# A change to a kernel

A Trainium2 kernel in Tile. Each change is traced through the code before it is run; then its result is given, and at the end why.

## The inputs

From the reference program:

~~~python
D_MODEL = 1024
BATCH = 1
SEQ = 256
DEPTH = 2
D_FF = ((8 * D_MODEL // 3 + 127) // 128) * 128
FFN_HALF = 0.5
N_SUB = 3
ML_HEADS = 4
ML_QK = D_MODEL // 2
ML_V = D_MODEL
ML_DK = ML_QK // ML_HEADS
ML_DV = ML_V // ML_HEADS
ML_CHUNK = 64
ML_IN = 2 * ML_QK + 2 * ML_V + 2 * ML_HEADS
MB_EXPAND = 2
MB_DI = MB_EXPAND * D_MODEL
MB_HEADDIM = 64
MB_HEADS = MB_DI // MB_HEADDIM
MB_GROUPS = 4
MB_HPG = MB_HEADS // MB_GROUPS
MB_STATE = 128
MB_CONV = 4
MB_CHUNK = 128
MB_CONV_DIM = MB_DI + 2 * MB_GROUPS * MB_STATE
MB_IN = 2 * MB_DI + 2 * MB_GROUPS * MB_STATE + MB_HEADS
N_MLSTM_LAYERS = (DEPTH + 1) // 2
N_MAMBA_LAYERS = DEPTH // 2
EPS = 1e-6
DEPTH_2 = 1
N_HEADS = 8
HEAD_DIM = 128
ATTN_WIDTH = N_HEADS * HEAD_DIM
CONV_WIDTH = 1024
CONV_K = 3
MOBA_BLOCK = 256
MOBA_TOPK = 3
Q_CHUNK = 8
N_BUCKETS = 32
MAX_DISTANCE = 128
IN_COLS = sum(IN_WIDTHS)
IN_OFFSETS = tuple(int(o) for o in np.cumsum(IN_WIDTHS)[:-1])
_drawn_inputs = setup_inputs
def setup_inputs(seed=0):
    out = dict(first_inputs(seed))
    for name, value in second_inputs(seed + 1).items():
        if name != "x":
            out[name + "_2"] = value
    return out
def setup_inputs(seed=0):
    import zlib
    import numpy as np
    out = dict(_drawn_inputs(seed))
    spreads = {}
    factors = {'mb_conv_b': 8.0, 'mb_D': 2.84, 'norm_g_2': 4.108, 'rel_bias_2': 14.412}
    for name, (base, spread) in spreads.items():
        noise = np.random.default_rng([zlib.crc32(name.encode()), seed]).standard_normal(out[name].shape)
        drawn = base * np.exp(spread * noise) if base else spread * noise
        out[name] = __import__('jax').numpy.asarray(drawn.astype(out[name].dtype))
    for name, factor in factors.items():
        out[name] = (out[name] * factor).astype(out[name].dtype)
    return out
~~~

## The kernel

This version passes the check below. Parts that the changes do not touch are left out, as marked.

~~~python
import math
from contextlib import ExitStack
import numpy as np
import concourse.bass as bass
import concourse.tile as tile
from concourse import mybir
from concourse._compat import with_exitstack
F32 = mybir.dt.float32
F32R = mybir.dt.float32r
AF = mybir.ActivationFunctionType
OP = mybir.AluOpType
PSUM = bass.MemoryType.PSUM
D = 1024
S = 256
KT = D // 128
D_FF = 2816
EPS = 1e-6
RAW_BUFS = 5
HL_BUFS = 6
AHEAD = 4
def bcast(row, n):
    return bass.AP(tensor=row.tensor, offset=row.offset, ap=[[0, 128], [1, n]])
class Stream:
    def __init__(self, nc, raw_pool, hl_pool):
        self.nc, self.raw_pool, self.hl_pool = nc, raw_pool, hl_pool
        self.pattern, self.turn = ("AV",), 0
        self.entries = []
        self.dma = self.cur = self.cur_unit = 0
        self.n_split = self.taken = self.freed = self.units = 0
        self.raws, self.hl, self.free_set = {}, {}, set()
    def add_w(self, src, a, b):
        n = a * b // 1024
        self.entries.append(("w", n, src, a, b))
        self.units += n
    def add_ada(self, src, a, b, info):
        self.entries.append(("ada", info, src, a, b))
    def add_call(self, fn):
        self.entries.append(("call", fn, None, 0, 0))
    def pump_dma(self):
        while self.dma < len(self.entries) and self.dma < self.cur + RAW_BUFS:
            kind, _, src, a, b = self.entries[self.dma]
            if kind != "call":
                raw = self.raw_pool.tile([128, 2048], F32, name="raw")
                self.nc.sync.dma_start(raw[:, :a * b].rearrange("p (a b) -> p a b", a=a), src)
                self.raws[self.dma] = raw
            self.dma += 1
    def step(self):
        if self.cur >= len(self.entries):
            return False
        kind, what, _, a, b = self.entries[self.cur]
        nc = self.nc
        self.pump_dma()
        if kind == "call":
            self.cur += 1
            what()
            return True
        raw = self.raws[self.cur]
        if kind == "ada":
            what[0](what, raw[:, :a * b].rearrange("p (a b) -> p a b", a=a))
            self.next_entry()
            return True
        if self.n_split - HL_BUFS >= self.freed:
            return False
        au = a // what
        hi = self.hl_pool.tile([128, 1024], F32R, name="hi")
        lo = self.hl_pool.tile([128, 1024], F32R, name="lo")
        cc = slice(1024 * self.cur_unit, 1024 * (self.cur_unit + 1))
        who = self.pattern[self.turn % len(self.pattern)]
        self.turn += 1
        if who[0] == "A":
            nc.scalar.copy(hi, raw[:, cc])
        else:
            nc.vector.tensor_copy(hi, raw[:, cc])
        (nc.vector if who[1] == "V" else nc.gpsimd).tensor_sub(lo, raw[:, cc], hi)
        self.hl[self.n_split] = tuple(t.rearrange("p (a b) -> p a b", a=au) for t in (hi, lo))
        self.n_split += 1
        self.cur_unit += 1
        if self.cur_unit == what:
            self.cur_unit = 0
            self.next_entry()
        return True
    def next_entry(self):
        self.raws.pop(self.cur)
        self.cur += 1
        self.pump_dma()
    def ahead(self, n=AHEAD):
        while self.n_split < self.taken + n:
            if not self.step():
                break
    def take(self, n=1):
        u = self.taken
        self.taken += n
        return list(range(u, u + n))
    def get(self, u):
        while self.n_split <= u:
            assert self.step(), (u, self.n_split, self.freed)
        return self.hl[u]
    def done(self, u):
        self.hl.pop(u)
        self.free_set.add(u)
        while self.freed in self.free_set:
            self.free_set.remove(self.freed)
            self.freed += 1
@with_exitstack
def tile_blocks(ctx: ExitStack, tc, x, c, ada_w, ada_b, norm_pre, norm_post, ffn_w1, ffn_w3, ffn_w2,
                ml_w_in, ml_b_gate, ml_norm_w, ml_w_out, mb_w_in, mb_conv_w, mb_conv_b, mb_dt_bias,
                mb_A_log, mb_D, mb_norm_w, mb_w_out, c_2, norm_g_2, w_ada_2, b_ada_2, w_in_2, conv_w_2,
                w_o_attn_2, w_o_conv_2, w_out_2, rel_bias_2, final_g_2, consts, out, sub0=0, n_sub=7):
    nc = tc.nc
    V, A, P, T = nc.vector, nc.scalar, nc.gpsimd, nc.tensor
    AX = mybir.AxisListType.X
    cst = ctx.enter_context(tc.tile_pool(name="cst", bufs=1))
    raw_pool = ctx.enter_context(tc.tile_pool(name="raw", bufs=RAW_BUFS))
    hl_pool = ctx.enter_context(tc.tile_pool(name="hl", bufs=HL_BUFS))
    top = ctx.enter_context(tc.tile_pool(name="top", bufs=3))
    small = ctx.enter_context(tc.tile_pool(name="small", bufs=4))
    psum = ctx.enter_context(tc.tile_pool(name="psum", bufs=4, space=PSUM))
    ctx.enter_context(tc.manual_schedule())
    mod_ctx = ExitStack()
    mod = mod_ctx.enter_context(tc.tile_pool(name="mod", bufs=1))
    acc = mod.tile([128, 3 * D], F32, name="acc")
    X = cst.tile([128, 2, D], F32, name="X")
    XH = cst.tile([128, KT, S], F32R, name="XH")
    XL = cst.tile([128, KT, S], F32R, name="XL")
    cC = cst.tile([128, 416], F32, name="cC")
    ident, tri, negm = cC[:, 0:128], cC[:, 128:256], cC[:, 256:384]
    ones = cst.tile([128, 128], F32, name="ones")
    eps = cst.tile([128, 1], F32, name="eps")
    colT = cst.tile([128, 120], F32, name="colT")
    nwT = colT[:, 104:120]
    convT = cst.tile([128, 120], F32, name="convT")
    isel = cst.tile([128, 32], F32R, name="isel")
    cs = cst.tile([128, 16], F32, name="cs")
    junk = cst.tile([128, 512], mybir.dt.bfloat16, name="junk")
    def pa(shape):
        return psum.tile(shape, F32, name="pa")
    def scr_tile():
        return top.tile([128, D], F32, name="scr")
    bg, queue = [], []
    def later(k, fn):
        queue.append([k, fn])
    def run():
        for e in list(queue):
            e[0] -= 1
            if e[0] <= 0:
                queue.remove(e)
                e[1]()
        if bg:
            try:
                next(bg[0])
            except StopIteration:
                bg.pop(0)
    def flush():
        while queue:
            queue.pop(0)[1]()
    def finish(gen=None):
        flush()
        while bg and (gen is None or gen in bg):
            run()
        flush()
    def mac(info, raw):
        _, n, k0, col, width = info
        assert owner[0] == n
        for kk in range(raw.shape[1]):
            k = k0 + kk + (8 if n == 6 else 0)
            for h in range(0, width, 1024):
                dst = acc[:, col + h:col + h + 1024]
                V.scalar_tensor_tensor(dst, raw[:, kk, h:h + 1024], cs[:, k:k + 1], dst, op0=OP.mult, op1=OP.add)
    st = Stream(nc, raw_pool, hl_pool)
    def ada_src(n):
        if n < 6:
            i, s = divmod(n, 3)
            return ada_w[i][:, s * 3 * D:(s + 1) * 3 * D], ada_b[i:i + 1, s * 3 * D:(s + 1) * 3 * D]
        return w_ada_2[0], b_ada_2[0:1, :]
    def ada_entries(n):
        w, _ = ada_src(n)
        o = [(w[k * 128:(k + 1) * 128, 0:2 * D].rearrange("(k p) n -> p k n", p=128), 1, 2 * D,
              (mac, n, k, 0, 2 * D)) for k in range(KT)]
        o += [(w[k * 128:(k + 2) * 128, 2 * D:3 * D].rearrange("(k p) n -> p k n", p=128), 2, D,
               (mac, n, k, 2 * D, D)) for k in range(0, KT, 2)]
        return o
    owner = [None]
    def acc_init(n):
        if n < n_sub:
            owner[0] = n
            P.memset(acc, 0.0)
            nc.sync.dma_start(acc[0:1, :], ada_src(n)[1])
    Gs, ABs = {}, {}
    def ada_cols(n):
        p = pa([128, 512])
        for j in range(16):
            T.matmul(p[:, j:j + 96], acc[:, j * 128:(j + 1) * 128], ones[:, 0:96], start=True, stop=True)
        g = colT[:, 16 + 8 * n:24 + 8 * n] if n < 6 else colT[:, 64:72]
        AB = ABs[n] = cst.tile([128, 16], F32, name="AB", bufs=2)
        V.scalar_tensor_tensor(AB[:, 0:8], p[:, 8:16], 1.0, g, op0=OP.add, op1=OP.mult)
        V.tensor_copy(AB[:, 8:16], p[:, 0:8])
    def ada_gate(n):
        G = Gs[n] = cst.tile([128, D], F32, name="G", bufs=2)
        if n < 6:
            nc.sync.dma_start(G, bcast(norm_post[n // 3, n % 3], D))
        for h in range(2):
            p = pa([128, 512])
            T.matmul(p, ones, acc[:, 2 * D + h * 512:2 * D + (h + 1) * 512], start=True, stop=True)
            gs = G[:, h * 512:(h + 1) * 512]
            if n < 6:
                V.scalar_tensor_tensor(gs, p, 1.0 if n % 3 == 1 else 0.5, gs, op0=OP.mult, op1=OP.mult)
            else:
                A.copy(gs, p)
    def reduce_mod(n):
        ada_cols(n)
        ada_gate(n)
        acc_init(n + 1)
    def rows(w, k0, nk, c0, n):
        return w[k0 * 128:(k0 + nk) * 128, c0:c0 + n].rearrange("(k p) n -> p k n", p=128), nk, n
    def grp(w, c0, n):
        if n == 512:
            return [rows(w, 0, 4, c0, 512), rows(w, 4, 4, c0, 512)]
        return [rows(w, 0, 8, c0, n)]
    def plan_ffn(i, j):
        w1, w3, w2 = ffn_w1[i, j], ffn_w3[i, j], ffn_w2[i, j]
        ps = []
        for g in range(6):
            n = 512 if g < 5 else 256
            ps += grp(w1, g * 512, n) + grp(w3, g * 512, n)
            if g:
                ps += [rows(w2, 4 * (g - 1) + 2 * h, 2, 0, D) for h in range(2)]
        return ps + [rows(w2, 20, 2, 0, D)]
    def plan_ml():
        w = ml_w_in[0]
        ps = grp(w, 1024, 512) + grp(w, 1536, 512) + grp(w, 2952, 128)
        for c0 in (0, 512, 2048, 2560):
            ps += grp(w, c0, 512)
        return ps + [rows(ml_w_out[0], 2 * k, 2, 0, D) for k in range(4)]
    def plan_mb():
        w, wo = mb_w_in[0], mb_w_out[0]
        z = lambda g: grp(w, 512 * g, 512)
        o = lambda g: [rows(wo, 4 * g + 2 * h, 2, 0, D) for h in range(2)]
        ps = z(0) + grp(w, 5024, 128) + grp(w, 4096, 512) + grp(w, 4608, 512)
        for g in range(4):
            ps += grp(w, 2048 + 512 * g, 512)
        return ps + z(1) + z(2) + z(3) + o(0) + o(1) + o(2) + o(3)
    def plan_hy():
        w = w_in_2[0]
        c = lambda i, j: grp(w, 1024 * i + 512 * j, 512)
        ps = c(2, 0) + c(2, 1) + c(0, 0) + c(1, 0) + c(0, 1) + c(1, 1)
        for j in range(2):
            ps += c(5, j) + c(6, j) + c(4, j) + c(7, j)
        ps += c(3, 0) + c(3, 1)
        for j in range(2):
            ps += c(8, j) + grp(w_o_attn_2[0], 512 * j, 512) + c(9, j) + grp(w_o_conv_2[0], 512 * j, 512)
        return ps + [rows(w_out_2[0], 2 * k, 2, 0, D) for k in range(4)]
    plans = [lambda: plan_ffn(0, 0), plan_ml, lambda: plan_ffn(0, 1), lambda: plan_ffn(1, 0),
             plan_mb, lambda: plan_ffn(1, 1), plan_hy]
    subs = {n: plans[n]() for n in range(sub0, n_sub)}
    e0 = ada_entries(sub0)
    for e in e0[:8]:
        st.add_ada(*e)
    extra, base = {}, 0
    for n in range(sub0, n_sub):
        ln = len(subs[n])
        if n == sub0:
            for q in range(4):
                extra.setdefault(4 + 2 * q, []).append(e0[8 + q])
            def gate_0():
                ada_gate(sub0)
                acc_init(sub0 + 1)
            extra.setdefault(13, []).append(gate_0)
        if n + 1 < n_sub:
            lo, hi = (13 if n == sub0 else 2), ln - 6
            at = np.linspace(lo, hi, 12)
            if n == 4:
                at = list(range(14, 26))
            for q, e in zip(at, ada_entries(n + 1)):
                extra.setdefault(base + int(q), []).append(e)
            extra.setdefault(base + ln - 4, []).append(lambda n=n: reduce_mod(n + 1))
        base += ln
    at = 0
    for n in range(sub0, n_sub):
        for p in subs[n]:
            st.add_w(*p)
            for e in extra.get(at, []):
                if callable(e):
                    st.add_call(e)
                else:
                    st.add_ada(*e)
            at += 1
    nc.sync.dma_start(X, x[0].rearrange("(t p) d -> p t d", p=128))
    with tc.tile_pool(name="rowc", bufs=1) as rc:
        crow = rc.tile([120, 128], F32, name="crow")
        crow2 = rc.tile([120, 128], F32, name="crow2")
        def load_rows(t, r0, src):
            n = math.prod(src.shape) // 128
            nc.scalar.dma_start(t[r0:r0 + n, :], bass.AP(tensor=src.tensor, offset=src.offset,
                                                         ap=[[128, n], [1, 128]]))
        for r0, src in ((0, c), (8, c_2), (16, norm_pre), (64, norm_g_2), (72, conv_w_2), (96, ml_norm_w), (104, mb_norm_w)):
            load_rows(crow, r0, src)
        nc.scalar.dma_start(cC, consts[:, 0:416])
        for r0, src in ((0, mb_conv_w), (96, mb_conv_b)):
            load_rows(crow2, r0, src)
        acc_init(sub0)
        V.memset(ones, 1.0)
        V.memset(eps, EPS)
        pc = pa([128, 512])
        T.transpose(pc[:, :120], crow, ident[:120, :120])
        T.transpose(pc[:, 128:248], crow2, ident[:120, :120])
        V.tensor_copy(colT, pc[:, :120])
        V.tensor_copy(convT, pc[:, 128:248])
        V.tensor_copy(isel, cC[:, 384:416])
        A.activation(cs, colT[:, 0:16], AF.Silu)
    def table(func):
        t = small.tile([128, 1], F32, name="tbl", bufs=1)
        A.activation(t, ones[:, 0:1], func)
    def rstd(ss, scale):
        A.activation(ss[:, 1:2], ss[:, 0:1], AF.Sqrt, scale=scale, bias=eps)
        V.reciprocal(ss[:, 1:2], ss[:, 1:2])
    halves = (slice(0, 512), slice(512, 1024))
    def rms(srcs, between=None):
        ss = small.tile([128, 4], F32, name="ss")
        for h in range(2):
            A.activation(junk, srcs[h], AF.Square, accum_out=ss[:, h:h + 1])
            if between is not None:
                between(h)
        V.tensor_add(ss[:, 2:3], ss[:, 0:1], ss[:, 1:2])
        rstd(ss[:, 2:4], 1.0 / D)
        return ss[:, 3:4]
    def post(tok, py, n):
        yg = scr_tile()
        def mul(h):
            hh = halves[1 - h]
            V.tensor_mul(yg[:, hh], py[1 - h], Gs[n][:, hh])
        r = rms(py, mul)
        for hh in halves:
            V.scalar_tensor_tensor(X[:, tok, hh], yg[:, hh], r, X[:, tok, hh], op0=OP.mult, op1=OP.add)
    def pre_scale(tok):
        xn = scr_tile()
        r = rms([X[:, tok, hh] for hh in halves])
        for hh in halves:
            V.tensor_scalar(xn[:, hh], X[:, tok, hh], r, None, op0=OP.mult)
        return xn
    def pre_tr(tok, xn, AB):
        hf = scr_tile()
        t0 = tok * 128
        ps = []
        for q in range(2):
            p = pa([128, 4, 128])
            ps.append(p)
            for k in range(4):
                kk = 4 * q + k
                T.transpose(p[:, k, :], xn[:, kk * 128:(kk + 1) * 128], ident)
        for k in range(4):
            for q in range(2):
                kk = 4 * q + k
                o, a, b = hf[:, kk * 128:(kk + 1) * 128], AB[:, kk:kk + 1], AB[:, 8 + kk:9 + kk]
                if q == 0:
                    A.activation(o, ps[q][:, k, :], AF.Identity, scale=a, bias=b)
                else:
                    V.tensor_scalar(o, ps[q][:, k, :], a, b, op0=OP.mult, op1=OP.add)
        for q in range(2):
            h = hf[:, halves[q]].rearrange("p (k t) -> p k t", k=4)
            kk = slice(4 * q, 4 * q + 4)
            o = XH[:, kk, t0:t0 + 128]
            if q == 0:
                V.tensor_copy(o, h)
            else:
                A.copy(o, h)
            V.tensor_sub(XL[:, kk, t0:t0 + 128], h, o)
    class Tail:
        def __init__(self, n):
            self.n, self.xn = n, {}
        def begin(self):
            table(AF.Sqrt)
            st.pattern = ("AP",)
        def y(self, tok, py):
            post(tok, py, self.n)
            if self.n + 1 < n_sub:
                self.xn[tok] = pre_scale(tok)
                if tok:
                    table(AF.Silu)
        def first(self):
            if self.n + 1 < n_sub:
                pre_tr(0, self.xn[0], ABs[self.n + 1])
        def second(self):
            pre_tr(1, self.xn[1], ABs[self.n + 1])
            st.pattern = ("AV",)
    def proj_t(n, xh, xl, evac):
        ps, nct, kk = {}, n // 128, 0
        while kk < KT:
            u, = st.take()
            hi, lo = st.get(u)
            nk = hi.shape[1]
            for ct in range(nct):
                if kk == 0:
                    ps[ct] = pa([128, S])
                cc = slice(ct * 128, (ct + 1) * 128)
                for k in range(nk):
                    x1, x2 = xh[:, kk + k], xl[:, kk + k]
                    last = kk + k == KT - 1
                    T.matmul(ps[ct], hi[:, k, cc], x1, start=(kk + k == 0), stop=False)
                    T.matmul(ps[ct], hi[:, k, cc], x2, start=False, stop=False)
                    T.matmul(ps[ct], lo[:, k, cc], x1, start=False, stop=last)
                if kk + nk == KT:
                    evac(ct, ps[ct])
                if ct + 1 == nct:
                    st.done(u)
                if nct == 1 or ct == nct // 2 - 1 or ct + 1 == nct:
                    st.ahead()
                    run()
            kk += nk
    def unit_b(hi, lo, xh, xl, k0, ps, tok):
        nk = hi.shape[1]
        tt = slice(tok * 128, (tok + 1) * 128)
        for k in range(nk):
            kk = k0 + k
            T.matmul(ps, xh[:, kk, tt], hi[:, k], start=(kk == 0), stop=False)
            T.matmul(ps, xh[:, kk, tt], lo[:, k], start=False, stop=False)
            T.matmul(ps, xl[:, kk, tt], hi[:, k], start=False, stop=(kk == KT - 1))
    def group_b(xh, xl, evac, between=None):
        us = st.take(4)
        if between is not None:
            for tok in range(2):
                ps = pa([128, 512])
                for i, u in enumerate(us):
                    hi, lo = st.get(u)
                    unit_b(hi, lo, xh, xl, 2 * i, ps, tok)
                    if tok:
                        st.done(u)
                    if tok or i > 1:
                        st.ahead()
                evac(tok, ps)
                if tok == 0:
                    between()
            return
        ps = [pa([128, 512]) for _ in range(2)]
        for i, u in enumerate(us):
            hi, lo = st.get(u)
            for tok in range(2):
                unit_b(hi, lo, xh, xl, 2 * i, ps[tok], tok)
                if i == 3:
                    evac(tok, ps[tok])
                if tok:
                    st.done(u)
                st.ahead()
                run()
    def unit_wide(u, gh, gl, k, py, tok, first, last):
        hi, lo = st.get(u)
        tt = slice(tok * 128, (tok + 1) * 128)
        for a, b, f, l in ((gh, hi, first, False), (gh, lo, False, False), (gl, hi, False, last)):
            for h in range(2):
                hh = slice(h * 512, (h + 1) * 512)
                T.matmul(py[tok][h], a[:, k, tt], b[:, 0, hh], start=f, stop=l)
    def wide(n, gh, gl, py, first):
        for k, u in enumerate(st.take(n)):
            for tok in range(2):
                unit_wide(u, gh, gl, k, py, tok, first and k == 0, False)
                if tok:
                    st.done(u)
                st.ahead()
                run()
    def wide_end(parts, py, tail):
        finish()
        us = [(u, gh, gl, k) for gh, gl, ks in parts for k, u in zip(ks, st.take(len(ks)))]
        tail.begin()
        for tok in range(2):
            for i, (u, gh, gl, k) in enumerate(us):
                if tok and i == 3:
                    tail.first()
                unit_wide(u, gh, gl, k, py, tok, False, i == len(us) - 1)
                if tok:
                    st.done(u)
                    st.ahead()
            tail.y(tok, py[tok])
    def y_pool(es):
        pool = es.enter_context(tc.tile_pool(name="psy", bufs=4, space=PSUM))
        return lambda: pool.tile([128, 512], F32, name="py")
    def transpose_split(src, gh, gl, p):
        for k in range(4):
            T.transpose(p[:, k], src[:, 128 * k:128 * k + 128], ident)
        A.copy(gh, p)
        V.tensor_sub(gl, p, gh)
    def split_later(g, gh, gl, k=1):
        later(k, lambda: A.copy(gh, g))
        later(k + 1, lambda: P.tensor_sub(gl, g, gh))
    def ffn(tail, between):
        with ExitStack() as es:
            work = es.enter_context(tc.tile_pool(name="ffn", bufs=2))
            py_tile = y_pool(es)
            py, prev = {}, None
            for g in range(6):
                n = 512 if g < 5 else 256
                sil = work.tile([128, 4, S], F32, name="sil")
                gf = work.tile([128, 4, S], F32, name="gf")
                gh = work.tile([128, 4, S], F32R, name="gh")
                gl = work.tile([128, 4, S], F32R, name="gl")
                if g == 0:
                    flat = lambda t: t.rearrange("p (t c) s -> p t (c s)", t=2)
                    sb, gb = flat(sil), flat(gf)
                    group_b(XH, XL, lambda tok, p: A.activation(sb[:, tok], p, AF.Silu), between)
                    group_b(XH, XL, lambda tok, p: V.tensor_mul(gb[:, tok], p, sb[:, tok]))
                    def transposes(gb, gh, gl):
                        yield
                        for tok in range(2):
                            p = py_tile().rearrange("p (k t) -> p k t", k=4)
                            tt = slice(128 * tok, 128 * tok + 128)
                            transpose_split(gb[:, tok], gh[:, :, tt], gl[:, :, tt], p)
                            yield
                    bg.append(transposes(gb, gh, gl))
                else:
                    def e1(ct, p):
                        A.activation(sil[:, ct], p, AF.Silu)
                    def e3(ct, p):
                        V.tensor_mul(gf[:, ct], p, sil[:, ct])
                        split_later(gf[:, ct], gh[:, ct], gl[:, ct])
                    proj_t(n, XH, XL, e1)
                    proj_t(n, XH, XL, e3)
                    if g == 1:
                        finish()
                        py = {t: [py_tile(), py_tile()] for t in range(2)}
                    if g < 5:
                        wide(4, *prev, py, g == 1)
                    else:
                        wide(2, *prev, py, False)
                        wide_end([(*prev, (2, 3)), (gh, gl, (0, 1))], py, tail)
                prev = (gh, gl)
    def log1p_exp(dst, e, shape):
        z = small.tile(shape, F32, name="lz", bufs=1)
        z2 = small.tile(shape, F32, name="lz2", bufs=1)
        V.tensor_scalar(z, e, 2.0, None, op0=OP.add)
        V.reciprocal(z, z)
        V.tensor_mul(z, z, e)
        V.tensor_mul(z2, z, z)
        V.tensor_scalar(dst, z2, 1.0 / 17.0, None, op0=OP.mult)
        for k in range(15, 1, -2):
            V.scalar_tensor_tensor(dst, dst, 1.0 / k, z2, op0=OP.add, op1=OP.mult)
        V.scalar_tensor_tensor(dst, dst, 1.0, z, op0=OP.add, op1=OP.mult)
        V.tensor_scalar(dst, dst, 2.0, None, op0=OP.mult)
    def mlstm(tail, between):
        with ExitStack() as es:
            wk = es.enter_context(tc.tile_pool(name="ml", bufs=1))
            py_tile = y_pool(es)
            NUM = wk.tile([128, 2, 4, 260], F32, name="NUM")
            SO = wk.tile([128, 2, D], F32, name="SO")
            bgt = wk.tile([128, 8], F32, name="bgt")
            FL = wk.tile([128, 2, 4], F32, name="FL")
            gh = wk.tile([128, KT, S], F32R, name="gh")
            gl = wk.tile([128, KT, S], F32R, name="gl")
            ready = set()
            nc.sync.dma_start(bgt, bcast(ml_b_gate[0], 8))
            with tc.tile_pool(name="mlc", bufs=1) as wc:
                V1 = wc.tile([128, 2, 4, 260], F32, name="V1")
                Q = wc.tile([128, 4, S], F32, name="Q")
                K = wc.tile([128, 4, S], F32, name="K")
                gT = wc.tile([128, S], F32, name="gT")
                P.memset(V1[:, :, :, 256:257], 1.0)
                for g in range(2):
                    group_b(XH, XL, lambda tok, p: A.copy(V1[:, tok, 2 * g:2 * g + 2, 0:256],
                                                          p.rearrange("p (h d) -> p h d", h=2)),
                            between if g == 0 else None)
                proj_t(128, XH, XL, lambda ct, p: A.copy(gT, p))
                def core():
                    t4 = lambda name: wc.tile([128, 2, 4], F32, name=name)
                    gt = wc.tile([128, 2, 8], F32, name="gt")
                    lf, tn, B, u, M = (t4(n) for n in ("lf", "tn", "B", "u", "M"))
                    r = wc.tile([128, 4], F32, name="r")
# ... lines 564 to 584 left out
                    def bc_rows(v):
                        ps = [py_tile().rearrange("p (h t) -> p h t", h=4) for _ in range(2)]
                        for t in range(2):
                            for h in range(4):
                                T.matmul(ps[t][:, h], v[:, t, h:h + 1].to_broadcast([128, 128]), ident,
                                         start=True, stop=True)
                        return ps
# ... lines 592 to 623 left out
                    yield
                    while "qk" not in ready:
                        yield
                    ps = {}
# ... lines 628 to 648 left out
                def norm(hp, tiles):
                    hs = slice(2 * hp, 2 * hp + 2)
                    den = wk.tile([128, 4, 4], F32, name="den", bufs=2)
# ... lines 652 to 666 left out
                    V.tensor_mul(den[:, 3], den[:, 0], den[:, 2])
                    while ("o", hp) not in ready:
                        yield
                    for t in range(2):
# ... lines 671 to 691 left out
                    yield
                bg.append(core())
                proj_t(512, XH, XL, lambda ct, p: A.copy(Q[:, ct], p))
                proj_t(512, XH, XL, lambda ct, p: A.activation(K[:, ct], p, AF.Copy, scale=float(128 ** -0.5)))
                ready.add("qk")
                for g in range(2):
                    group_b(XH, XL, lambda tok, p: A.activation(SO[:, tok, halves[g]], p, AF.Sigmoid))
                    ready.add(("o", g))
                    if g == 0:
                        bg.append(norm(0, py_tile))
                finish()
            bg.append(norm(1, lambda: pa([128, 512])))
            py = {t: [py_tile(), py_tile()] for t in range(2)}
            wide(4, gh, gl, py, True)
            wide_end([(gh, gl, (4, 5, 6, 7))], py, tail)
    def mamba(tail, between):
        with ExitStack() as es:
            pm = es.enter_context(tc.tile_pool(name="mb", bufs=1))
            XS = pm.tile([128, 2, 2048], F32, name="XS")
            GM = pm.tile([128, 4, 2, 128], F32, name="GM")
            C1 = pm.tile([128, 4, 128], F32, name="C1")
            Bt = pm.tile([128, 4, 128], F32, name="Bt")
            R = pm.tile([128, S], F32R, name="R")
            bc = pm.tile([128, 3, 32], F32, name="bc")
            dt = pm.tile([128, 2, 32], F32, name="dt")
            a = pm.tile([128, 2, 32], F32, name="a")
            ws = pm.tile([128, 32], F32, name="ws")
            ea = pm.tile([128, 32], F32, name="ea")
# ... lines 720 to 723 left out
            def z_group(g, between=None):
                zs[g] = pm.tile([128, 2, 512], F32, name="zs", bufs=3)
                group_b(XH, XL, lambda tok, p: A.copy(zs[g][:, tok], p), between)
                ready.add(("z", g))
            z_group(0, between)
            ce = ExitStack()
            cpool = ce.enter_context(tc.tile_pool(name="psc", bufs=4, space=PSUM))
            def cp():
                return cpool.tile([128, 512], F32, name="cp")
            with tc.tile_pool(name="mbp", bufs=4) as pp, tc.tile_pool(name="mbq", bufs=1) as pq:
                BT = pq.tile([128, 4, S], F32, name="BT")
                CT = pq.tile([128, 4, S], F32, name="CT")
                dT = pq.tile([128, S], F32, name="dT")
                xc = {}
                def conv(ch, ct, p, dst):
                    pad = pp.tile([128, 259], F32, name="pad")
                    y = pp.tile([128, S], F32, name="cy")
# ... lines 741 to 745 left out
                    def taps():
                        for k in (2, 1, 0):
                            V.scalar_tensor_tensor(y, pad[:, k:k + 256], w(k), y, op0=OP.mult, op1=OP.add)
                    def last():
                        A.activation(dst, y, AF.Silu)
                        ready.add(("conv", ch))
                    later(2 + ct // 2, taps)
                    later(4 + ct // 2, last)
                def wait_conv(c0):
                    while any(("conv", c0 + i) not in ready for i in range(4)):
                        yield
                def dt_math():
                    tn = pq.tile([128, 2, 32], F32, name="tn")
                    da = pq.tile([128, 2, 64], F32, name="da")
                    sp = pq.tile([128, 2, 32], F32, name="sp")
                    rh = pq.tile([128, S], F32R, name="rh")
# ... lines 762 to 817 left out
                def x_tr(g):
                    yield from wait_conv(4 * g)
                    yield
                    for t in range(2):
                        p = cp().rearrange("p (c d) -> p c d", c=4)
                        for ct in range(4):
                            T.transpose(p[:, ct], xc[g][:, ct, chunk(t)], ident)
                        yield
                        A.copy(XS[:, t, 512 * g:512 * (g + 1)], p.rearrange("p c d -> p (c d)"))
                    ready.add(("x", g))
                proj_t(128, XH, XL, lambda ct, p: A.copy(dT, p))
                st.pattern = ("AV", "AP", "VV", "AP")
                bg.append(dt_math())
                proj_t(512, XH, XL, lambda ct, p: conv(16 + ct, ct, p, BT[:, ct]))
                proj_t(512, XH, XL, lambda ct, p: conv(20 + ct, ct, p, CT[:, ct]))
                bg.append(bc_math())
                for g in range(4):
                    xc[g] = scr_tile().rearrange("p (c t) -> p c t", c=4)
                    proj_t(512, XH, XL, lambda ct, p: conv(4 * g + ct, ct, p, xc[g][:, ct]))
                    bg.append(x_tr(g))
                st.pattern = ("AV",)
                z_group(1)
                finish()
            pc = es.enter_context(tc.tile_pool(name="mbc", bufs=1))
            xdt = pc.tile([128, 2, 512], F32, name="xdt")
# ... lines 843 to 845 left out
            def core(g, bank):
                hs = slice(8 * g, 8 * g + 8)
                yo = XS[:, :, 512 * g:512 * (g + 1)]
                W = scr_tile()
# ... lines 850 to 855 left out
                for s in range(9):
                    i = s - 1
                    if 0 <= i < 4:
                        if i % 2 == 0:
                            E2 = scr_tile()
                        E = Es[i] = E2[:, 512 * (i % 2):512 * (i % 2) + 512].rearrange("p (j t) -> p j t", j=2)
# ... lines 862 to 903 left out
                    yield
                gates.append(gating(g, bank))
            def gating(g, bank):
                yo = XS[:, :, 512 * g:512 * (g + 1)]
                while ("z", g) not in ready:
                    yield
                A.activation(zs[g], zs[g], AF.Silu)
# ... lines 911 to 913 left out
                ss = small.tile([128, 2, 2], F32, name="ssm")
# ... lines 915 to 922 left out
                gh = pc.tile([128, 4, S], F32R, name="gh", bufs=2)
                gl = pc.tile([128, 4, S], F32R, name="gl", bufs=2)
# ... lines 925 to 937 left out
            def both(gens):
                gens = list(gens)
                while gens or gates:
                    if gens:
                        try:
                            next(gens[0])
                        except StopIteration:
                            gens.pop(0)
                    if gates:
                        try:
                            next(gates[0])
                        except StopIteration:
                            gates.pop(0)
                    yield
            def until(test):
                while not test():
                    run()
            pab = lambda: pa([128, 512])
            bg.append(both([core(0, cp), core(1, cp)]))
            z_group(2)
            until(lambda: 0 in gcur)
# ... lines 959 to 962 left out
            py = {t: [py_tile(), py_tile()] for t in range(2)}
            bg.append(both([core(2, pab), core(3, pab)]))
            wide(4, *gcur[0], py, True)
            wide(4, *gcur[1], py, False)
            until(lambda: 2 in gcur)
            wide(4, *gcur[2], py, False)
            finish()
            wide_end([(*gcur[3], (0, 1, 2, 3))], py, tail)
    def hybrid(between):
        with ExitStack() as es:
            py_tile = y_pool(es)
            ph = es.enter_context(tc.tile_pool(name="hy", bufs=1))
            at = ph.tile([128, 8, S], F32, name="at")
            CH = ph.tile([128, 8, S], F32R, name="CH")
            CL = ph.tile([128, 8, S], F32R, name="CL")
            with tc.tile_pool(name="hya", bufs=1) as pq:
                TB = pq.tile([128, 8, S], F32, name="TB")
                VV = pq.tile([128, 2, D], F32, name="VV")
                Q = at
                K = pq.tile([128, 8, S], F32, name="K")
                nc.sync.dma_start(TB, bass.AP(tensor=rel_scr.tensor, offset=rel_scr.offset + 127,
                                              ap=[[8 * 384 - 1, 128], [384, 8], [1, S]]))
                for g in range(2):
                    group_b(XH, XL, lambda tok, p: A.copy(VV[:, tok, halves[g]], p), between if g == 0 else None)
                parts = (slice(0, 256), slice(256, 384))
                def head(h):
# ... lines 989 to 992 left out
                    L = pq.tile([128, 384], F32, name="L", bufs=3)
                    m = small.tile([128, 6], F32, name="mx")
# ... lines 995 to 1012 left out
                    PT = pq.tile([128, 384], F32, name="PT", bufs=2)
# ... lines 1014 to 1019 left out
                    yield
                    A.copy(at[:, h], p[:, 0:256])
                def attention():
                    live = []
                    for s in range(4 * 8 + 8):
                        if s % 4 == 0 and s < 32:
                            live.append(head(s // 4))
                        for g in list(live):
                            try:
                                next(g)
                            except StopIteration:
                                live.remove(g)
                        yield
                for j in range(2):
                    proj_t(512, XH, XL, lambda ct, p: A.activation(Q[:, 4 * j + ct], p, AF.Copy,
                                                                  scale=float(128 ** -0.5)))
                    proj_t(512, XH, XL, lambda ct, p: A.copy(K[:, 4 * j + ct], p))
                bg.append(attention())
                with tc.tile_pool(name="hyc", bufs=1) as pc:
                    u = pc.tile([128, 4, 258], F32, name="u")
                    y = pc.tile([128, 4, S], F32, name="y")
                    P.memset(u[:, :, 0:2], 0.0)
                    w = lambda k, ch: colT[:, 72 + 8 * k + ch:73 + 8 * k + ch]
                    for j in range(2):
                        def e_cc(ct, p):
                            A.copy(u[:, ct, 2:258], p)
                        def e_cx(ct, p):
                            ch = 4 * j + ct
                            V.tensor_mul(u[:, ct, 2:258], p, u[:, ct, 2:258])
                            def taps():
                                for k in (1, 0):
                                    V.scalar_tensor_tensor(y[:, ct], u[:, ct, k:k + 256], w(k, ch), y[:, ct],
                                                           op0=OP.mult, op1=OP.add)
                            later(1, lambda: A.activation(y[:, ct], u[:, ct, 2:258], AF.Copy, scale=w(2, ch)))
                            later(2, taps)
                        def e_cb(ct, p):
                            V.tensor_mul(y[:, ct], p, y[:, ct])
                        def e_gc(ct, p):
                            tmp = pc.tile([128, S], F32, name="tmp", bufs=4)
                            A.activation(tmp, p, AF.Silu)
                            later(1, lambda: P.tensor_mul(tmp, tmp, y[:, ct]))
                            split_later(tmp, CH[:, 4 * j + ct], CL[:, 4 * j + ct], 3)
# ... lines 1062 to 1064 left out
            po = es.enter_context(tc.tile_pool(name="hyo", bufs=1))
            AH = po.tile([128, 8, S], F32R, name="AH")
            AL = po.tile([128, 8, S], F32R, name="AL")
            MH = po.tile([128, 8, S], F32R, name="MH")
            ML = po.tile([128, 8, S], F32R, name="ML")
            fg = po.tile([128, D], F32, name="fg")
            nc.sync.dma_start(fg, bcast(final_g_2, D))
            for j in range(2):
                def e_ga(ct, p):
                    tmp = po.tile([128, S], F32, name="tmp", bufs=4)
                    k = 4 * j + ct
                    A.activation(tmp, p, AF.Silu)
                    later(1, lambda: P.tensor_mul(tmp, tmp, at[:, k]))
                    split_later(tmp, AH[:, k], AL[:, k], 3)
                proj_t(512, XH, XL, e_ga)
            for j in range(2):
                ym = po.tile([128, 4, S], F32, name="ym")
# ... lines 1082 to 1087 left out
                def e_yc(ct, p):
                    k = 4 * j + ct
                    V.tensor_mul(sc[:, ct], p, sc[:, ct])
                    later(1, lambda: P.tensor_add(ym[:, ct], ym[:, ct], sc[:, ct]))
                    split_later(ym[:, ct], MH[:, k], ML[:, k], 2)
                proj_t(512, CH, CL, e_yc)
            flush()
            class Last(Tail):
                def begin(self):
                    table(AF.Sqrt)
                def first(self):
                    pass
                def y(self, tok, py):
                    yg = scr_tile()
                    for h, hh in enumerate(halves):
                        V.tensor_mul(yg[:, hh], py[h], Gs[6][:, hh])
                        V.tensor_add(X[:, tok, hh], X[:, tok, hh], yg[:, hh])
                    r = rms([X[:, tok, hh] for hh in halves])
                    for hh in halves:
                        V.scalar_tensor_tensor(X[:, tok, hh], X[:, tok, hh], r, fg[:, hh], op0=OP.mult, op1=OP.mult)
                        nc.sync.dma_start(out[0, 128 * tok:128 * (tok + 1), hh], X[:, tok, hh])
# ... lines 1109 to 1111 left out
    rel_scr = nc.dram_tensor("rel_scr", [128, 8 * 384], F32).ap()
    def bias_table():
        with tc.tile_pool(name="rel", bufs=1) as wr:
            rel = wr.tile([128, 8], F32, name="rel")
            oh = wr.tile([128, 384], F32, name="oh")
            st8 = wr.tile([128, 8, 384], F32, name="st8")
# ... lines 1118 to 1125 left out
            nc.scalar.dma_start(rel_scr, st8.rearrange("p h j -> p (h j)"))
    st.pump_dma()
    prev = Tail(sub0 - 1)
    for t in range(2):
        prev.xn[t] = pre_scale(t)
    if n_sub > 6:
        bias_table()
    while st.cur < 8:
        st.step()
    ada_cols(sub0)
    prev.first()
    for n in range(sub0, n_sub):
        tail = Tail(n)
        if n == 1:
            mlstm(tail, prev.second)
        elif n == 4:
            mamba(tail, prev.second)
        elif n == 6:
            mod_ctx.close()
            hybrid(prev.second)
        else:
            ffn(tail, prev.second)
        prev = tail
    if n_sub < 7:
        mod_ctx.close()
# ... lines 1151 to 1164 left out
_INS = ['x', 'c', 'ada_w', 'ada_b', 'norm_pre', 'norm_post', 'ffn_w1', 'ffn_w3', 'ffn_w2', 'ml_w_in',
# ... lines 1166 to 1168 left out
_OUTS = [((1, 256, 1024), 'float32')]
def kernel(**inputs):
# ... lines 1171 to 1177 left out
    for name, a in [(n, inputs[n]) for n in _INS] + [("consts", constants())]:
        a = _np.ascontiguousarray(a)
        arrays[f"in_{name}_dram"] = a
        args.append(nc.dram_tensor(f"in_{name}_dram", a.shape, _mybir.dt.from_np(a.dtype), kind="ExternalInput").ap())
    for i, (shape, dtype) in enumerate(_OUTS):
        dt = _mybir.dt.from_np(_np.dtype(dtype))
        args.append(nc.dram_tensor(f"out_{i}_dram", shape, dt, kind="ExternalOutput").ap())
# ... lines 1185 to 1189 left out
~~~

## The check

Each version is built for the chip and then run in the instruction-level simulator with its race detector on. The run must end, and the outputs must be finite and agree with the reference within bounds. A version can fail by a data race, a semaphore race, a deadlock, NaN or inf, wrong values, a read of memory that it has not written, or a refusal by the build. The simulator fills memory that was never written with NaN and refuses most reads of bytes that still belong to an earlier tile. Tile gives a tile its slot at its first write; tiles of one tag take their slots in the order in which the code first writes them, while other ready work may be reordered; a deadlock over slots is found when the kernel is built.

## Change 1, to the kernel above

~~~diff
--- before.py
+++ after.py
@@ -70,7 +70,7 @@
         if who[0] == "A":
             nc.scalar.copy(hi, raw[:, cc])
         else:
-            nc.vector.tensor_copy(hi, raw[:, cc])
+            (nc.vector if who[0] == "V" else nc.gpsimd).tensor_copy(hi, raw[:, cc])
         (nc.vector if who[1] == "V" else nc.gpsimd).tensor_sub(lo, raw[:, cc], hi)
         self.hl[self.n_split] = tuple(t.rearrange("p (a b) -> p a b", a=au) for t in (hi, lo))
         self.n_split += 1
@@ -136,7 +136,10 @@
         return psum.tile(shape, F32, name="pa")
     def scr_tile():
         return top.tile([128, D], F32, name="scr")
-    bg, queue = [], []
+    bg, queue, safe = [], [], []
+    def safe_point():
+        while safe:
+            safe.pop(0)()
     def later(k, fn):
         queue.append([k, fn])
     def run():
@@ -260,19 +263,22 @@
         ln = len(subs[n])
         if n == sub0:
             for q in range(4):
-                extra.setdefault(4 + 2 * q, []).append(e0[8 + q])
+                extra.setdefault((3, 4, 6, 7)[q], []).append(e0[8 + q])
             def gate_0():
                 ada_gate(sub0)
                 acc_init(sub0 + 1)
-            extra.setdefault(13, []).append(gate_0)
+            extra.setdefault(9, []).append(gate_0)
         if n + 1 < n_sub:
-            lo, hi = (13 if n == sub0 else 2), ln - 6
+            lo, hi, end = (12, 20, 22) if n == sub0 else (4, ln - 6, ln - 4)
             at = np.linspace(lo, hi, 12)
+            if n == 1 and sub0 == 0:
+                at = [-8, -7, -6, -5, -4, -3, 4, 5, 6, 8, 9, 10]
+                end = 12
             if n == 4:
-                at = list(range(14, 26))
+                at = range(14, 26)
             for q, e in zip(at, ada_entries(n + 1)):
                 extra.setdefault(base + int(q), []).append(e)
-            extra.setdefault(base + ln - 4, []).append(lambda n=n: reduce_mod(n + 1))
+            extra.setdefault(base + end, []).append(lambda n=n: reduce_mod(n + 1))
         base += ln
     at = 0
     for n in range(sub0, n_sub):
@@ -280,7 +286,7 @@
             st.add_w(*p)
             for e in extra.get(at, []):
                 if callable(e):
-                    st.add_call(e)
+                    st.add_call(lambda e=e: safe.append(e))
                 else:
                     st.add_ada(*e)
             at += 1
@@ -369,7 +375,6 @@
             self.n, self.xn = n, {}
         def begin(self):
             table(AF.Sqrt)
-            st.pattern = ("AP",)
         def y(self, tok, py):
             post(tok, py, self.n)
             if self.n + 1 < n_sub:
@@ -381,8 +386,8 @@
                 pre_tr(0, self.xn[0], ABs[self.n + 1])
         def second(self):
             pre_tr(1, self.xn[1], ABs[self.n + 1])
-            st.pattern = ("AV",)
     def proj_t(n, xh, xl, evac):
+        safe_point()
         ps, nct, kk = {}, n // 128, 0
         while kk < KT:
             u, = st.take()
@@ -415,6 +420,8 @@
             T.matmul(ps, xh[:, kk, tt], lo[:, k], start=False, stop=False)
             T.matmul(ps, xl[:, kk, tt], hi[:, k], start=False, stop=(kk == KT - 1))
     def group_b(xh, xl, evac, between=None):
+        if between is None:
+            safe_point()
         us = st.take(4)
         if between is not None:
             for tok in range(2):
@@ -424,7 +431,7 @@
                     unit_b(hi, lo, xh, xl, 2 * i, ps, tok)
                     if tok:
                         st.done(u)
-                    if tok or i > 1:
+                    if tok:
                         st.ahead()
                 evac(tok, ps)
                 if tok == 0:
@@ -450,6 +457,7 @@
                 T.matmul(py[tok][h], a[:, k, tt], b[:, 0, hh], start=f, stop=l)
     def wide(n, gh, gl, py, first):
         for k, u in enumerate(st.take(n)):
+            safe_point()
             for tok in range(2):
                 unit_wide(u, gh, gl, k, py, tok, first and k == 0, False)
                 if tok:
@@ -462,12 +470,15 @@
         tail.begin()
         for tok in range(2):
             for i, (u, gh, gl, k) in enumerate(us):
-                if tok and i == 3:
-                    tail.first()
                 unit_wide(u, gh, gl, k, py, tok, False, i == len(us) - 1)
                 if tok:
                     st.done(u)
-                    st.ahead()
+                    if i < 2:
+                        st.pattern = ("PP",)
+                        st.ahead(3 + i)
+                        st.pattern = ("AV",)
+            if tok:
+                tail.first()
             tail.y(tok, py[tok])
     def y_pool(es):
         pool = es.enter_context(tc.tile_pool(name="psy", bufs=4, space=PSUM))
~~~

### Trace

1. Hunks in order.
 - `Stream.step`: the `hi` copy can now run on GpSimd when `who[0]` is "P". It touches `raw` and `hi` (F32R), both in SBUF.
 - New list `safe` and function `safe_point()`.
 - Schedule: the last four ada entries of sub 0 move to keys 3, 4, 6, 7, and `gate_0` moves to 9. Sub 0's entries for n=1 sit at 12..20 with the call at 22. Sub 1 uses keys -8..-3 and 4..10 with its call at 12. Other subs start at 4.
 - Calls now append to `safe` instead of running inside `step`.
 - `begin` and `second` no longer set `st.pattern`.
 - `safe_point()` is added in `proj_t`, in `group_b` without `between`, and per unit in `wide`.
 - `group_b` with `between`: token 0 no longer calls `ahead`.
 - `wide_end`: `tail.first()` moves behind all token-1 units. `ahead(3)` and `ahead(4)` run under "PP" for i=0,1 only.

2. GpSimd copy. The source `raw[:, cc]` and the output `hi` are both SBUF tiles of 1024 elements per partition. The Trainium skill's GPSIMD page lists `tensor_copy` among its operations and forbids only PSUM. `P.tensor_sub` already writes F32R `lo` from the same `raw`. Does the sub read `hi` before the copy has written it? Each Q7 core serves its own 16 partitions in both instructions, so no core reads another's bytes, and the tile dependency on `hi` is recorded. The Trainium skill does not say how F32R rounding is done on GpSimd. If hi kept more bits than the PE uses, only the few tail units would be affected. This stays a small doubt.

3. Unit counts. Every 2048-element entry gives 2 units; the 128-column entry gives 1. FFN plan length: 4 + 4*6 + (1+1+2) + 1 = 33 entries, 66 units. mLSTM: 4+1+8+4 = 17 entries, 33 units. Mamba: 2+1+4+8+6+8 = 29 entries, 57 units.

4. Does `gate_0` run before a mac for n=1 hits `assert owner[0] == n`? Entry 9 ends at n_split=20. After g1's projections taken=16 and n_split=20, and `ahead` stops there. `wide(4, *prev, py, g == 1)` takes units 16..19, so taken=20. At k=0 the safe list is empty. Its first `ahead` processes the call, then splits to freed+6 = 22, and to 23 after `done(16)`. At k=1 `safe_point()` runs `gate_0`, so owner=1. The first mac for n=1 follows entry 12, at n_split=26. The four gate macs sit at entries 3..7, before the call. The order holds.

5. Sub 0's `reduce_mod(1)`: the macs end at key 20 and the call follows entry 22, at n_split=46. In g3's `wide` (units 40..43, taken=44, freed=40), the limit is 46. The call is handled before the line `if self.n_split - HL_BUFS >= self.freed`, so it lands in `safe` at k=0 and runs at k=1. It ends in `acc_init(2)`. The first n=2 mac is at key 33-8=25, n_split=52. The assertion is satisfied again.

6. Sub 1: the n=2 macs finish at key 10 and the call follows entry 12, n_split=25. The group for SO half 0 ends with taken=21 and n_split=25. The second group takes 21..24; its `safe_point` is empty, and its first `ahead` queues the call. Next come `finish()`, `bg.append(norm(1, ...))` and `wide`. `safe_point()` at k=0 precedes the first `run()`, so `norm(1)` has not started and holds no `pa` tile. `reduce_mod(2)` then has the whole bank pool available.

7. Slots of G and AB, bufs=2. `Gs[2]` reuses `Gs[0]`, last read in sub 0's tail, which is issued before. `ABs[2]` reuses `ABs[0]`, read only by the first pre_tr pair. `Gs[1]` and `ABs[1]` stay in the other slot until sub 1's tail and sub 1's `second`. Generation 3 is created in sub 2, after those reads.

8. FFN subs 2, 3 and 5: macs end at 27, call after 29, n_split=60. In g5 the w1 projection takes 56 and 57; at taken=58 the target is 62 and the limit is freed+6=64, so the call is queued. `safe_point()` at the start of the w3 `proj_t` runs it, with w1's PSUM tiles already evacuated. `ABs[n+1]` and `Gs[n+1]` therefore exist before `tail.first()`. For n=5 the list is empty before `mod_ctx.close()` releases `acc`.

9. Mamba: keys 14..25, call also at 25 but appended after the ada entry. Units: o(0) starts at 41 and entry 25 ends at n_split=51. `wide(4, *gcur[1], ...)` takes 45..48; at k=0 freed=45 allows 51, and the call is queued. At k=1 `reduce_mod(5)` runs and takes three `pa` tiles in turn. Could `core(2, pab)` or `core(3, pab)` hold so many `pa` tiles across a yield that in-order issue blocks? The deciding lines of `core` are left out. Before the change the call ran in the same loop, about two `run()` calls earlier, also among these generators. The printed lines show no cycle, but this remains an open risk.

10. `wide_end`: us has 4 units from u0, so taken=u0+4. Token 1, i=0: freed=u0+1, `ahead(3)` wants n_split=u0+7 and the limit is u0+7. The reused `hi`/`lo` slot was read last by unit u0's token-1 matmuls, issued just before. At i=1 the target u0+8 equals the limit u0+8. With i≥2 nothing is split, and `get` finds its units ready. The next group's four units are exactly u0+4..u0+7, so dropping `ahead` in token 0 starves nothing. In sub 0's first group, `get` steps by itself with freed=0 and n_split at most 4.

11. Does a call or foreign mac fall in those PP steps? The next sub's first macs, if it has any, follow its entry 4 (in mamba its entry 14), beyond unit 8, and `acc_init` has run by then. Sub 1's early macs, keys up to 30, carry owner 2, set in step 5.

12. Moved `tail.first()`: scr order stays yg0, xn0, hf0, yg1, xn1, hf1 in three slots. xn0's slot is retaken by xn1 after its transposes are issued. The two `pa` tiles of `pre_tr` are free because `finish()` drained the queue and every evacuation is issued. py tiles sit in the other pool, so no bank is shared. XH/XL token 0 is written after the projections that read it. Next sub's token 0 reads it afterwards.

13. Pattern removal: the default is "AV", mamba sets its own list and restores "AV", and `wide_end` restores "AV". No stale "PP" survives.

14. Sync queue: the bias DMA in `acc_init` waits for `P.memset`, which waits for the gate matmuls. All of these were issued earlier and depend only on loads already queued ahead of them. No cycle forms.

15. Weighing. The ownership assertions, slot limits and PSUM uses all close. The riskiest new access is the GpSimd split into a just-freed `hi`/`lo` slot, closed by `st.done(u)` coming after `unit_wide` and by the `HL_BUFS` limit. The remaining doubts are mamba's hidden `core` around `reduce_mod(5)`, which would deadlock, and F32R rounding on GpSimd. The forecast is that the version passes.

Verdict before the run: it passes the check (chance of passing: 82 in 100).

### Result

The version passed the check.

## Why change 1 passed

A near version deadlocked:

~~~text
DeadlockException: Deadlock detected!
Tile pa_1606 (needed by I-1607, InstMatmult from kernel.py::192) is waiting for a slot of tag 'pa' (without tag= or offset=, a tile's tag is its name) of pool 'psum' (bufs=4); all of that tag's slots are held by pa_1532, pa_1539, pa_1550, pa_1557.
If the tiles on a line above must be live at the same time, raise bufs= for their tag or give some of them another tag.
  line 1188, in kernel: with _tile.TileContext(nc) as tc:
~~~

From that version to this one (the hunks that bear on the fault; 4 others are left out):

~~~diff
--- before.py
+++ after.py
@@ -137,5 +137,8 @@
     def scr_tile():
         return top.tile([128, D], F32, name="scr")
-    bg, queue = [], []
+    bg, queue, safe = [], [], []
+    def safe_point():
+        while safe:
+            safe.pop(0)()
     def later(k, fn):
         queue.append([k, fn])
@@ -261,11 +264,11 @@
         if n == sub0:
             for q in range(4):
-                extra.setdefault(4 + 2 * q, []).append(e0[8 + q])
+                extra.setdefault((3, 4, 6, 7)[q], []).append(e0[8 + q])
             def gate_0():
                 ada_gate(sub0)
                 acc_init(sub0 + 1)
-            extra.setdefault(13, []).append(gate_0)
+            extra.setdefault(9, []).append(gate_0)
         if n + 1 < n_sub:
-            lo, hi, end = (13, 22, 24) if n == sub0 else (4, ln - 6, ln - 4)
+            lo, hi, end = (12, 20, 22) if n == sub0 else (4, ln - 6, ln - 4)
             at = np.linspace(lo, hi, 12)
             if n == 1 and sub0 == 0:
@@ -284,5 +287,5 @@
             for e in extra.get(at, []):
                 if callable(e):
-                    st.add_call(e)
+                    st.add_call(lambda e=e: safe.append(e))
                 else:
                     st.add_ada(*e)
@@ -385,6 +387,6 @@
         def second(self):
             pre_tr(1, self.xn[1], ABs[self.n + 1])
-            st.pattern = ("AV",)
     def proj_t(n, xh, xl, evac):
+        safe_point()
         ps, nct, kk = {}, n // 128, 0
         while kk < KT:
@@ -419,4 +421,6 @@
             T.matmul(ps, xl[:, kk, tt], hi[:, k], start=False, stop=(kk == KT - 1))
     def group_b(xh, xl, evac, between=None):
+        if between is None:
+            safe_point()
         us = st.take(4)
         if between is not None:
@@ -454,4 +458,5 @@
     def wide(n, gh, gl, py, first):
         for k, u in enumerate(st.take(n)):
+            safe_point()
             for tok in range(2):
                 unit_wide(u, gh, gl, k, py, tok, first and k == 0, False)
~~~

The riskiest place is a modulation call that takes `pa` tiles while a projection holds them. `proj_t` with n=512 keeps four `pa` tiles open until `kk + nk == KT`, and the pool has four. In the near version `st.add_call(e)` ran the call inside `st.ahead()`, and sub 0's `reduce_mod(1)` sat after entry 24, at n_split=50. `ahead` reaches it at taken=47, in g4's w1 projection, on its third unit (46). The call's matmul needs a fifth tile, while the matmuls that finish the four come later in TensorE's program. The message fits: four holders, then `pa_1606`. That line 192 is a matmul of `ada_cols` is likely.

Here the call goes to `safe`, which `proj_t` and `group_b` (only without `between`) empty before they open any tile of their own, and `wide`, which opens none, empties before each unit. The end also moves to 22 (n_split=46), reached in g3's `wide`, which accumulates in `py` tiles. By the code moving the end to 22 alone removes this deadlock; not run separately. The original kernel had the call after entry 29, met at taken=57 in g5's 256-column projection, after its first `ct`, with one tile live. The rule, bufs=4 slots against tiles live at once, comes from the message and the code.

On a chip. No chip run of this version is shown, and a pass in the simulator leaves that open.

The trace in hindsight. The forecast was right. Steps 5, 6, 8 and 9 decided it by placing each `reduce_mod` at a `safe_point()`, but none named the four tiles that `proj_t` holds, the reason those points are needed. Step 8 is false: "at taken=58 the target is 62 and the limit is freed+6=64, so the call is queued". It is queued at taken=57, target 61, limit 62; it still runs before w3. Step 1's "Other subs start at 4" does not hold for mamba, whose keys are 14..25, as step 9 says. Step 9 rested on left-out lines of `core`; the pass settles that no slot deadlock is there. It also settles step 2's F32R doubt for the simulator only.

To carry over. When deferred work is moved in a prefetch stream, count at the moment it is reached how many PSUM tiles of the work's tag the surrounding loop holds open, and compare that plus the work's own tiles live at the same time with the bufs of that tag.
